# A change to a kernel

A Trainium2 kernel in raw Bass. Each change is traced through the code before it is run; then its result is given, and at the end why.

## The inputs

From the reference program:

~~~python
D_MODEL = 1024
BATCH = 1
SEQ = 256
DEPTH = 4
DEC_BATCH = 8
DEC_SEQ = 8
PAST_LEN = 2048
PAGE_SIZE = 128
N_MIXERS = 4
EPS = 1e-6
CHUNK = 128
D_A = D_MODEL
A_GROUPS = 8
A_GDIM = D_A // A_GROUPS
POOL_WINDOWS = (2, 4, 8, 16)
POOL_GROUPS = len(POOL_WINDOWS)
POOL_GDIM = D_MODEL // POOL_GROUPS
POOL_BUF = max(POOL_WINDOWS) - 1
D_C = D_MODEL
CONV_WIDTH = 31
CONV_BUF = CONV_WIDTH - 1
GDN_HEADS = 8
GDN_DK = 128
GDN_DV = 128
GDN_CONV = 4
GDN_BUF = GDN_CONV - 1
GDN_QKV = GDN_HEADS * (2 * GDN_DK + GDN_DV)
GDN_CHUNK = 64
D_FF = 2816
FFN_CONV = 3
FFN_BUF = FFN_CONV - 1
N_A = (DEPTH + 3) // 4
N_B = (DEPTH + 2) // 4
N_C = (DEPTH + 1) // 4
N_D = DEPTH // 4
kernel_name = 'hybrid_chunkmlp_pool_conformer_gdn_step'
F32 = jnp.float32
~~~

The reference program's inputs, by name, type and shape:

~~~text
x_prompt: float32 [1, 256, 1024]
x_sample: float32 [8, 8, 1024]
state_pool: float32 [1, 8, 15, 1024]
state_conv: float32 [1, 8, 30, 1024]
state_gdn_conv: float32 [1, 8, 3, 3072]
state_gdn_S: float32 [1, 8, 8, 128, 128]
state_ffn_conv: float32 [4, 8, 2, 2816]
norm_mix_g: float32 [4, 1024]
norm_ffn_g: float32 [4, 1024]
norm_final_g: float32 [1024]
a_w_in: float32 [1, 1024, 2048]
a_b_in: float32 [1, 2048]
a_ln_g: float32 [1, 1024]
a_ln_b: float32 [1, 1024]
a_w_s: float32 [1, 8, 128, 128]
a_b_s: float32 [1, 8, 128]
a_w_out: float32 [1, 1024, 1024]
b_w_grp: float32 [1, 4, 256, 256]
b_scale: float32 [1, 1024]
c_w_pw1: float32 [1, 1024, 2048]
c_b_pw1: float32 [1, 2048]
c_w_dw: float32 [1, 31, 1024]
c_b_dw: float32 [1, 1024]
c_ln_g: float32 [1, 1024]
c_ln_b: float32 [1, 1024]
c_w_pw2: float32 [1, 1024, 1024]
c_b_pw2: float32 [1, 1024]
d_w_qkv: float32 [1, 1024, 3072]
d_w_conv: float32 [1, 4, 3072]
d_w_ab: float32 [1, 1024, 16]
d_dt_bias: float32 [1, 8]
d_a_log: float32 [1, 8]
d_w_g: float32 [1, 1024, 1024]
d_o_norm_g: float32 [1, 128]
d_w_out: float32 [1, 1024, 1024]
f_w_up: float32 [4, 1024, 5632]
f_w_dw: float32 [4, 3, 2816]
f_b_dw: float32 [4, 2816]
f_w_down: float32 [4, 2816, 1024]
~~~

## The kernel

This version passes the check below. Parts that the changes do not touch are left out, as marked.

~~~python
from contextlib import ExitStack
import concourse.bass as bass
from concourse import mybir
F32 = mybir.dt.float32
F32R = mybir.dt.float32r
ACT = mybir.ActivationFunctionType
ALU = mybir.AluOpType
P = 128
D = 1024
KT = D // P
SEQ, NB, DEC = 256, 8, 8
NT = SEQ + NB * DEC
# ... lines 13 to 19 left out
CONVW = 31
PETAPS = 14
POOLW = (2, 4, 8, 16)
CHUNK = 64
CHUNKS = SEQ // CHUNK
TW = 3 * P
HEADS = 8
# ... lines 27 to 29 left out
FW, PW, CW, QW = padded(2), padded(15), padded(30), padded(3)
def _columns():
    at, out = 0, {}
# ... lines 33 to 38 left out
COL, NCOL = _columns()
# ... lines 40 to 62 left out
def padded_at(h):
    return h + SEQ
class Steps:
    def __init__(self, eng, sem):
        self.eng, self.sem, self.n, self.off = eng, sem, 0, 0
    def mark(self, ins):
        ins.then_inc(self.sem, 1)
        self.n += 1
    def wait(self, but=0):
        self.eng.wait_ge(self.sem, self.off + (self.n - but))
    def enter(self, b, first, per):
        self.at, self.per = self.n, per
        self.off = b * per
        self.n -= first * per
# ... lines 77 to 81 left out
def trunk_kernel(nc, t, out, layers=DEPTH):
    ctx = ExitStack()
    with ctx:
        def sb(name, shape, dt=F32):
            return ctx.enter_context(nc.sbuf_tensor(name, shape, dt))
        def sem(name):
            return ctx.enter_context(nc.semaphore(name))
        bank = [ctx.enter_context(nc.psum_tensor(f"bank{i}", [P, 512], F32)) for i in range(8)]
        acc = bank[:4]
        stat = bank[4]
        mixb = bank[5:8]
# ... lines 93 to 104 left out
        R = sb("R", [P, NT])
# ... lines 106 to 111 left out
        fpad = [sb(f"fpad{i}", [P, QW]) for i in range(2)]
        ftap = [sb(f"ftap{i}", [P, QW]) for i in range(2)]
        fsil = [sb(f"fsil{i}", [P, QW]) for i in range(2)]
        fst = sb("fst", [P, 24 * 24])
        fnew = sb("fnew", [P, 24 * 27])
# ... lines 117 to 120 left out
        raw_full = [sem(f"raw_full{i}") for i in range(SLOTS)]
        hi_ready, lo_ready, unit_done = sem("hi_ready"), sem("lo_ready"), sem("unit_done")
        evac = sem("psum_evacuated")
        g_hi, g_ready = sem("g_hi"), sem("g_ready")
        sq_ready, ssq_ready = sem("sq_ready"), sem("ssq_ready")
        stat_done, std_ready = sem("stat_done"), sem("std_ready")
        h_mid, h_hi, h_ready = sem("h_mid"), sem("h_hi"), sem("h_ready")
        tap_ready, sil_ready = sem("tap_ready"), sem("sil_ready")
        hist_ready, tail_ready = sem("history_ready"), sem("tail_ready")
        par_in, x_in, fst_in, mix_in = sem("par_in"), sem("x_in"), sem("fst_in"), sem("mix_in")
        consts = sem("consts")
        dve_steps = sem("dve_steps")
        ln_sum, ln_stat, ln_std = sem("ln_sum"), sem("ln_stat"), sem("ln_std")
        gelu_done = sem("gelu_done")
        v_ready, vT_done, vtok_ready, mixed = sem("v_ready"), sem("vT_done"), sem("vtok_ready"), sem("mixed")
        mix_read = sem("mix_read")
        sig_ready, z_ready, ca_done = sem("sig_ready"), sem("z_ready"), sem("ca_done")
        conv_in, pool_in = sem("conv_in"), sem("pool_in")
        diag_ready, conv_done, conv_read = sem("diag_ready"), sem("conv_done"), sem("conv_read")
        gdn_in, rows_stored, rows_in = sem("gdn_in"), sem("rows_stored"), [sem("rows_in0"), sem("rows_in1")]
# ... lines 141 to 146 stand in the diff
        scores_ready, lt_ready, qt_ready = sem("scores_ready"), sem("lt_ready"), sem("qt_ready")
        kv_scaled, tt_ready, t_turned, t_ready = sem("kv_scaled"), sem("tt_ready"), sem("t_turned"), sem("t_ready")
        lt_done, b_ready, tb_done, inv_ready = sem("lt_done"), sem("b_ready"), sem("tb_done"), sem("inv_ready")
        w_done, u_done, w_ready = sem("w_done"), sem("u_done"), sem("w_ready")
        sv_done, vs_ready, vs_turned, vns_ready = sem("sv_done"), sem("vs_ready"), sem("vs_turned"), sem("vns_ready")
        vx_ready, sdec_ready, sx_done, ss_ready = sem("vx_ready"), sem("sdec_ready"), sem("sx_done"), sem("ss_ready")
        vn_ready, ws_done, su_done, s_ready = sem("vn_ready"), sem("ws_done"), sem("su_done"), sem("s_ready")
        o_done, osq_ready, osum_done, osd_ready = sem("o_done"), sem("osq_ready"), sem("osum_done"), sem("osd_ready")
        y_ready, y_stored, fout, stored = sem("y_ready"), sem("y_stored"), sem("fout"), sem("stored")
        def col(name, i=0):
            at = COL[name] + i if isinstance(i, int) else i + COL[name]
            return par[:, at:at + 1] if isinstance(at, int) else par[:, bass.ds(at, 1)]
        def tile_of(buf, m, width=NT):
            return buf[:, m * width:(m + 1) * width] if isinstance(m, int) else buf[:, bass.ds(m * width, width)]
        def prompt(ap):
            return ap[:, 0:SEQ]
        def sample(ap, b=NB):
            return ap[:, SEQ:NT].rearrange("p (b t) -> p b t", b=b)
        def in_pad(ap, h, first, n):
# ... lines 166 to 172 stand in the diff
        wbd = M[0:64, at + 1024:at + 1536]
        bsb = M[:, at + 1536:at + 2560]
        vtok = [M[:, at + 2560 + 384 * i:at + 2560 + 384 * (i + 1)] for i in range(2)]
        hp = [M[:, PW * i:PW * (i + 1)] for i in range(2)]
        lv = [M[:, PW * (2 + i):PW * (3 + i)] for i in range(2)]
        pst = M[:, 4 * PW:4 * PW + KT * NB * 15]
        pnew = M[:, 4 * PW + KT * NB * 15:4 * PW + KT * (2 * NB + 1) * 15]
        Z3 = M[:, 0:KT * NT]
        zpad = M[:, KT * NT:KT * NT + KT * CW]
        DVETAPS = CONVW - PETAPS
# ... lines 183 to 192 left out
        qk = place(2 * HEADS * NT)
# ... lines 194 to 200 left out
        kh, kb, qh, vf, kdec = two(TW), two(TW), two(TW), two(TW), two(TW)
        LT, TT, kw = two(TW), two(TW), two(TW)
        WQ = two(2 * NT)
        VN = two(CHUNKS * P)
        VNs = [ssq[:, 0:P], ssq[:, P:2 * P]]
        vsT = two(2 * NB * DEC)
        gate = [hb[:, :] for hb in hbuf]
        cols = place(3 * 5 * HEADS)
        dc = place(8)
        rqb, rkb, gcb = ([bx[x][:, NT * i:NT * (i + 1)] for x in range(2)] for i in range(3))
        beb = [a[:, :] for a in tmp]
        Tm = [bx[x][:, 0:TW] for x in range(2)]
        VX = bx
# ... lines 214 to 219 stand in the diff
        zeroed = [a[:, NT:TW] for a in (kh + vf)] + VN + VNs + [G1, RW, sq[0][:, NT:TW], sq[1][:, NT:TW]] \
            + [f[:, 0:3] for f in fpad]
        scr_g = nc.dram_tensor("scr_g", [HEADS, 2, NT], F32).ap()
        scr_n = nc.dram_tensor("scr_n", [2 * HEADS, NT], F32).ap()
        GDN_STORED = 18 + 1 + 2 * HEADS
        ZEROS = 11 + len(zeroed)
        BETA, GC, KDEC, EG = 0, 32, 64, 96
        C_BETA, C_GC, C_KDEC, C_EG, C_BEG = (HEADS * i for i in range(5))
        def tile3(ap):
            return ap.rearrange("p (n t) -> p n t", n=3)
        def bcast(ap, n, w):
            return ap.rearrange("p (n t) -> p n t", n=1).to_broadcast([P, n, w])
        def sampled(ap, n=DEC):
            return ap.rearrange("p (b t) -> p b t", b=NB)
        G_READY, RW_READY, RN_READY, ROWS_READY = 3, 4, 5, 6
        GT_READY, RW_READY_A = 5, 7
# ... lines 236 to 241 left out
        def _(sp):
            sp.dma_start(par[:, :], t["par"]).then_inc(par_in, 16)
            sp.dma_start(X[:, :], t["x"]).then_inc(x_in, 16)
            def load(name, l, b, k):
                u = b * 4 + (START[name, l] + k)
                if not isinstance(u, int) or u >= SLOTS:
                    sp.wait_ge(lo_ready, u - (SLOTS - 1))
                arr = t[name][l] if name[0] == "f" else t[name]
                if name == "f_down":
                    a, z = PARTS[k][0] * P, PARTS[k][1] * P
                    src = arr[b, :, a:z] if isinstance(b, int) else \
                        arr[bass.ds(b, 1), :, a:z].rearrange("a p n -> (a p) n")
                else:
                    z, a = arr.shape[-1], 0
                    src = arr[b * 4 + k, :, :] if isinstance(b, int) else \
# ... lines 257 to 263 left out
            def gdn_state_stores(b):
                for x in range(2):
# ... lines 266 to 268 left out
                    for name, buf in (("gdn_Sp", Sst[x]), ("gdn_Ss", SS[x])):
                        dst = out[name][h] if isinstance(h, int) else \
                            out[name][bass.ds(h, 1), :, :].rearrange("a p n -> (a p) n")
                        sp.dma_start(dst, buf).then_inc(stored, 16)
            def gdn_pair_loads(b):
                for k in range(SLOTS):
                    load("d_vg", 3, b, k)
                if isinstance(b, int):
# ... lines 277 to 279 left out
                for x in range(2):
                    h = b * 2 + x
                    if isinstance(b, int):
# ... lines 283 to 298 left out
            for name, l, n, w in phases:
                first = 0
                if name == "a_in":
                    for k in range(SLOTS):
                        load(name, l, 0, k)
                    first = 1
# ... lines 305 to 307 left out
                if name == "d_ab":
                    sp.wait_ge(unit_done, START["d_ab", 3])
                    sp.wait_ge(fout, 48)
                    sp.dma_start(dmask, t["d_mask"]).then_inc(gdn_in, 16)
                    sp.dma_start(fst[:, :], t["d_st"]).then_inc(gdn_in, 16)
                if name == "d_vg":
                    gdn_pair_loads(0)
                    with sp.Fori(1, 4) as b:
                        gdn_pair_loads(b)
                    continue
                if name == "d_out":
# ... lines 319 to 325 stand in the diff
                    if l > 0:
                        sp.wait_ge(fout, 16 * l)
                    sp.dma_start(fst[:, 0:FT * 16], t["f_st"][l]).then_inc(fst_in, 16)
                with sp.Fori(first, n // 4) as b:
                    for k in range(SLOTS):
                        load(name, l, b, k)
                if name == "f_up":
                    if l == 0:
                        sp.wait_ge(unit_done, START["f_up", 0] + 1)
                        sp.dma_start(out["chunk_v"], V3.rearrange("p (m t) -> p m t", t=NT)[:, :, 128:NT])\
# ... lines 336 to 339 left out
                    if l == 1:
                        sp.wait_ge(unit_done, START["f_up", 1] + 1)
                        sp.dma_start(out["pool"], pnew).then_inc(stored, 16)
                        if layers > 2:
                            sp.wait_ge(stored, 32)
                            for m in range(KT):
                                sp.dma_start(in_pad(tile_of(zpad, m, CW), 30, 0, 30), t["c_st"][m])\
                                    .then_inc(conv_in, 16)
                    if l == 2:
                        sp.wait_ge(unit_done, START["f_up", 2] + 1)
                        for m in range(KT):
                            z = tile_of(zpad, m, CW)
                            sp.dma_start(out["conv_p"][m], z[:, SEQ:SEQ + 30]).then_inc(stored, 16)
                            sp.dma_start(out["conv_s"][m], in_pad(z, 30, DEC, 30)).then_inc(stored, 16)
                        if layers > 3:
                            sp.wait_ge(stored, 32 + 16 * 16)
                if name == "f_down":
                    sp.wait_ge(tail_ready, (l + 1) * FT)
                    sp.dma_start(out["ffn"][l], fnew[:, 0:FT * 18]).then_inc(fout, 16)
            for m in range(KT):
                sp.wait_ge(y_ready, m + 1)
                sp.dma_start(out["y"][:, m * NT:(m + 1) * NT], tile_of(X, m)).then_inc(y_stored, 16)
            sp.wait_ge(y_stored, 16 * KT)
            sp.wait_ge(fout, 16 * layers)
            sp.wait_ge(stored, 16 * (1, 2, 18, GDN_STORED)[layers - 1])
        @block.gpsimd
        def _(pool):
# ... lines 367 to 372 left out
            for i in range(2):
                pool.memset(fpad[i][:, :], 0.0).then_inc(consts, 1)
            def split_lo(u, k, w):
                pool.wait_ge(hi_ready, u + 1)
                if not isinstance(u, int) or u >= SLOTS:
                    pool.wait_ge(unit_done, u - (SLOTS - 1))
                pool.tensor_tensor(wlo[k][:, 0:w], raw[k][:, 0:w], whi[k][:, 0:w].bitcast(F32),
                                   ALU.subtract).then_inc(lo_ready, 1)
            def conv_body(b):
                for i in range(2):
# ... lines 383 to 387 left out
                    at = m * CONVW + (COL["c_dw"] + DVETAPS)
# ... lines 389 to 392 left out
            def gdn_pair(b):
# ... lines 394 to 408 left out
                for x in range(2):
                    h = b * 2 + x
                    pool.wait_ge(sv_done, h + 1)
                    last = sampled(eg[x][:, SEQ:NT])[:, :, DEC - 1:DEC].to_broadcast([P, NB, P])
                    pool.tensor_tensor(sampled(SS[x]), sampled(SS[x]), last, ALU.mult).then_inc(sdec_ready, 1)
# ... lines 414 to 419 left out
            for name, l, n, w in phases:
                u0, first = START[name, l], 0
                if name == "a_in":
                    for k in range(4):
                        split_lo(k, k, w)
                    first = 1
# ... lines 426 to 431 left out
                if name == "d_out":
                    first = 1
# ... lines 434 to 462 left out
        def _(pe):
            def unit(u, k, hh, hl, dst, tiles, start=True, stop=True, ready=None):
                pe.wait_ge(hi_ready, u + 1)
                pe.wait_ge(lo_ready, u + 1)
                for n, kt in enumerate(tiles):
# ... lines 468 to 473 left out
                    ins = nc.tensor.matmul(dst, wl, h, start=False, stop=stop and n == len(tiles) - 1)
# ... lines 475 to 531 left out
            def v_transposes(g):
# ... lines 533 to 535 left out
                v, dst = tile_of(V3, g), mixb[g % 2]
# ... lines 537 to 539 left out
            def position_mix(g):
# ... lines 541 to 543 left out
                vt, w, dst = vtok[g % 2], wsT[:, g * 128:(g + 1) * 128], mixb[2]
# ... lines 545 to 559 left out
            if layers > 2:
                u0 = START["c_pw1", 2]
                def conv_taps_of(m, i):
# ... lines 563 to 566 left out
                    z, at = tile_of(zpad, m, CW), padded_at(30)
                    zs = z[:, at:at + NB * 38].rearrange("p (b t) -> p b t", b=NB)
                    for part in range(2):
                        for n in range(PETAPS):
                            k = DVETAPS + n
                            src = zs[:, :, k:k + DEC] if part else z[:, k:k + SEQ]
                            dst = sample(mixb[i]) if part else prompt(mixb[i])
                            ins = nc.tensor.matmul(dst, diag[i][:, n * P:(n + 1) * P], src,
                                                   start=n == 0, stop=n == PETAPS - 1)
                    ins.then_inc(conv_done, 1)
# ... lines 577 to 592 left out
            if layers > 3:
                u0 = START["d_ab", 3]
                pe.wait_ge(evac, u0)
# ... lines 596 to 599 left out
                def l2_sum(n, i):
                    pe.wait_ge(l2sq_ready, n + 1)
                    for c in range(3):
                        at = n + 16 * c
                        dst = mixb[0][:, at:at + 1] if isinstance(at, int) else mixb[0][:, bass.ds(at, 1)]
                        ins = nc.tensor.matmul(dst, sq[i][:, c * P:(c + 1) * P], ones[:, 0:1], start=True, stop=True)
                    ins.then_inc(l2sums, 1)
                def turn(dst, src, n=3, w=P):
                    for c in range(n):
                        ins = nc.tensor.transpose(dst[0:w, c * P:(c + 1) * P], src[:, c * w:(c + 1) * w], ident[:, :])
                    return ins
                u0 = START["d_qk", 3]
                for k in range(4):
                    in_unit(u0 + k, k)
                    if k == 0:
                        pe.wait_ge(ab_v, G_READY)
                        turn(mixb[1], G1).then_inc(ab_t, 1)
                    if k == 3:
                        l2_sum(0, 0)
                pe.wait_ge(ab_a, GT_READY)
                for c in range(3):
                    ins = nc.tensor.matmul(mixb[2][:, c * P:(c + 1) * P], gT[:, c * P:(c + 1) * P],
                                           mincl[:, c * P:(c + 1) * P], start=True, stop=True)
                ins.then_inc(ab_t, 1)
                with pe.Fori(1, 4) as b:
# ... lines 625 to 631 left out
                pe.wait_ge(ab_a, RW_READY_A)
                turn(mixb[1], RW).then_inc(ab_t, 1)
                pe.wait_ge(ab_v, RN_READY)
                turn(mixb[2], rnc, w=16).then_inc(ab_t, 1)
                def gdn_pair(b):
                    u0 = START["d_vg", 3]
                    if not isinstance(b, int):
# ... lines 639 to 645 left out
                    for x in range(2):
                        h, (ba, bb, bc, bd) = b * 2 + x, bank[4 * x:4 * x + 4]
                        if x == 0:
                            pe.wait_ge(evac, b * 4 + (u0 + 4))
                            if isinstance(b, int):
                                pe.wait_ge(ab_v, ROWS_READY)
                                pe.wait_ge(std_ready, 7)
                        pe.wait_ge(kb_ready, h + 1)
                        for c in T3:
                            nc.tensor.matmul(T(ba, c, (P, P, 64)[c]), T(kh[x], c), T(kb[x], c, (P, P, 64)[c]),
                                             start=True, stop=True)
                        for c in T3:
                            ins = nc.tensor.matmul(T(bb, c, (P, P, 64)[c]), T(kh[x], c), T(qh[x], c, (P, P, 64)[c]),
# ... lines 659 to 665 stand in the diff
                        turn(bank[4 * x], TT[x]).then_inc(t_turned, 1)
                    for lev in range(5):
                        n = 3 if lev < 2 else 2
                        for x in range(2):
                            ba = bank[4 * x]
                            if lev == 0:
                                pe.wait_ge(t_ready, b * 2 + (x + 1))
                            else:
                                pe.wait_ge(inv_ready, b * 10 + (2 * (lev - 1) + x + 1))
                            for c in range(n):
                                ins = nc.tensor.matmul(T(ba, c), T(LT[x], c), T(Tm[x], c), start=True, stop=True)
                            ins.then_inc(lt_done, 1)
                        for x in range(2):
# ... lines 679 to 682 left out
                            for c in range(n):
                                ins = nc.tensor.matmul(T(bc, c), T(Bm[x], c), T(TT[x], c), start=True, stop=True)
                            if lev < 4:
                                for c in range(n):
                                    ins = nc.tensor.matmul(T(bb, c), T(TT[x], c), T(Bm[x], c), start=True, stop=True)
                            ins.then_inc(tb_done, 1)
                    for x in range(2):
                        ba, bb, bc, bd = bank[4 * x:4 * x + 4]
                        pe.wait_ge(inv_ready, b * 10 + (9 + x))
                        for c in T3:
                            w = (P, P, 64)[c]
                            ins = nc.tensor.matmul(T(ba, c, w), T(kw[x], c), T(TT[x], c, w), start=True, stop=True)
                        ins.then_inc(w_done, 1)
                        nc.tensor.matmul(T(bb, 0), T(TT[x], 0), T(vp[x], 0), start=True, stop=True).then_inc(u_done, 1)
                    for x in range(2):
# ... lines 698 to 705 left out
                        for s_ in range(NB):
                            rhs = WQ[x].rearrange("p (n t) -> p n t", n=2)[:, :, SEQ + s_ * DEC:SEQ + (s_ + 1) * DEC]
                            dst = bd[:, SEQ:TW].rearrange("p (n t) -> p n t", n=2)[:, :, s_ * DEC:(s_ + 1) * DEC]
                            nc.tensor.matmul(dst, SS[x][:, s_ * P:(s_ + 1) * P], rhs, start=s_ == 0, stop=False)
                        nc.tensor.matmul(bd[:, NT:TW], T(vp[x], 2), TT[x][:, SEQ:NT], start=False, stop=True)\
                            .then_inc(sv_done, 1)
                    for c in range(1, CHUNKS):
# ... lines 713 to 725 left out
                        for x in range(2):
# ... lines 727 to 730 left out
                            ins = nc.tensor.matmul(bd[:, lo:lo + CHUNK], T(VN[x], c), QT[x][:, lo:lo + CHUNK],
# ... lines 732 to 736 left out
                            if c == CHUNKS - 1:
                                ins.then_inc(o_done, 1)
# ... lines 739 to 757 left out
        def _(act):
            def split_hi(u, full, k, w):
                act.wait_ge(raw_full[k], full)
                if not isinstance(u, int) or u >= SLOTS:
                    act.wait_ge(unit_done, u - (SLOTS - 1))
                nc.scalar.activation(whi[k][:, 0:w], raw[k][:, 0:w], ACT.Copy).then_inc(hi_ready, 1)
# ... lines 764 to 772 left out
            def separate(index):
                if not isinstance(index, int):
                    act.wait_ge(par_in, 16)
# ... lines 776 to 799 left out
            def up_body(l, b, first=False, last=False):
                u0, h0 = START["f_up", l], htile(l, True)
                for i in range(2):
# ... lines 803 to 811 left out
                    nc.scalar.activation(mixb[i][:, 0:FW - 2], mixb[i][:, 0:FW - 2], ACT.Silu,
                                         bias=col("f", j * 4 + (l * FT * 4 + 3))).then_inc(sil_ready, 1)
                    new = tile_of(fnew, j, 18).rearrange("p (b t) -> p b t", b=NB + 1)
                    nc.scalar.activation(new, tails(fpad[i], 2), ACT.Copy).then_inc(tail_ready, 1)
# ... lines 816 to 848 left out
            for n in range(16):
# ... lines 850 to 852 left out
                act.wait_ge(evac, n + 1)
                nc.scalar.activation(tile_of(V3 if n < 8 else U3, n % 8), tmp[n % 2][:, :],
                                     ACT.Gelu_apprx_tanh, bias=col("a_b", (8 + n) % 16)).then_inc(gelu_done, 1)
            std(ln_stat, 2, ln_std)
            for g in range(KT):
# ... lines 858 to 860 left out
                nc.scalar.activation(vtok[g % 2][:, 0:256], mixb[g % 2][:, 0:256], ACT.Copy)
                nc.scalar.activation(vtok[g % 2][0:64, 256:384], mixb[g % 2][0:64, 256:384], ACT.Copy)\
# ... lines 863 to 874 left out
            if layers > 2:
                u0 = START["c_pw1", 2]
                def glu_body(b, first=False):
                    for i in range(2):
                        m = b * 2 + i
                        ahead(u0, b, 2 * i, UNIT)
                        if first and i == 0:
                            std(stat_done, 5, std_ready)
                        ahead(u0, b, 2 * i + 1, UNIT)
                        act.wait_ge(evac, b * 4 + (u0 + 2 * i + 2))
                        separate(m)
                        nc.scalar.activation(tmb[i][:, :], tmb[i][:, :], ACT.Sigmoid,
                                             bias=col("c_b1", m * 2 + 1)).then_inc(sig_ready, 1)
                glu_body(0, True)
                with act.Fori(1, 3) as b:
# ... lines 890 to 892 left out
                for m in range(KT):
                    h0 = htile(2, False)
                    act.wait_ge(ca_done, m + 1)
                    act.wait_ge(h_ready, h0 + m - 1)
                    nc.scalar.activation(hbuf[m % 2][:, :], tmp[m % 2][:, :], ACT.Silu,
                                         scale=col("c_lg", m), bias=col("c_lb", m)).then_inc(h_mid, 1)
                    hidden_hi(h0 + m, m, m % 2)
                out_phase("c_pw2", 2)
                ffn(2)
            if layers > 3:
                for q in range(4):
                    ahead(START["d_ab", 3], 0, q, 0)
# ... lines 905 to 926 stand in the diff
                act.wait_ge(ab_v, 2)
                nc.scalar.activation(KD[:, 0:NT], KD[:, 0:NT], ACT.Exp, scale=-1.0).then_inc(ab_a, 1)
                act.wait_ge(ab_a, 2)
# ... lines 930 to 938 stand in the diff
                    split_hi(u0 + k, 16 * (u0 // 4 + 1), k, UNIT)
                act.wait_ge(ab_v, RW_READY)
                nc.scalar.activation(RW[EG:EG + 32, 0:NT], G1[EG:EG + 32, 0:NT], ACT.Exp).then_inc(ab_a, 1)
                nc.scalar.activation(RW[KDEC:KDEC + 32, 0:NT], KD[KDEC:KDEC + 32, 0:NT], ACT.Exp).then_inc(ab_a, 1)
                act.wait_ge(l2sums, 16)
                ns = mixb[0][:, 0:48].rearrange("p (c two) -> p c two", two=2)
                rs = rnc.rearrange("p (c two) -> p c two", two=2)
                nc.scalar.activation(rs[:, :, 0], ns[:, :, 0], ACT.Sqrt, scale=float(P), bias=dc[:, 1:2]).then_inc(ab_a, 1)
                nc.scalar.activation(rs[:, :, 1], ns[:, :, 1], ACT.Sqrt, bias=eps[:, 0:1]).then_inc(ab_a, 1)
                act.wait_ge(ab_t, 3)
                nc.scalar.activation(cols.rearrange("p (n f h) -> p n f h", n=3, f=5)[:, :, 0:4, :],
                                     mixb[1][:, 0:TW].rearrange("p (n f h) -> p n f h", n=3, f=4)[:, :, :, 0:HEADS],
                                     ACT.Copy).then_inc(ab_a, 1)
                def gdn_pair(b):
                    u0 = START["d_vg", 3]
                    for x in range(2):
                        h = b * 2 + x
                        act.wait_ge(conv_taps, h + 17)
                        nc.scalar.activation(fsil[x][:, 0:QW - 3], ftap[x][:, 0:QW - 3], ACT.Tanh).then_inc(tanh_ready, 1)
                        act.wait_ge(evac, b * 4 + (u0 + 2 * x + 2))
                        nc.scalar.activation(gtanh[x], gate[x], ACT.Tanh).then_inc(tanh_ready, 1)
# ... lines 960 to 964 left out
                    for x in range(2):
                        act.wait_ge(t_turned, b * 2 + (x + 1))
                        nc.scalar.activation(Tm[x], bank[4 * x][:, 0:TW], ACT.Copy).then_inc(t_ready, 1)
                    for k in range(4):
                        split_hi(b * 4 + (u0 + 4 + k), b * 16 + 16 * (u0 // 4 + 2), k, UNIT)
                    for x in range(2):
                        act.wait_ge(w_done, b * 2 + (x + 1))
                        nc.scalar.activation(WQ[x][:, NT:2 * NT], bank[4 * x][:, 0:NT], ACT.Copy, scale=-1.0)\
# ... lines 973 to 983 left out
                with act.Fori(1, 4) as b:
# ... lines 985 to 990 left out
        def _(dve):
            S = Steps(dve, dve_steps)
            vec = nc.vector
            def hidden_lo(t_, kt, i):
                dve.wait_ge(h_hi, t_ + 1)
                vec.tensor_tensor(tile_of(Hl, kt), hbuf[i][:, :], tile_of(Hh, kt).bitcast(F32),
                                  ALU.subtract).then_inc(h_ready, 1)
            def residual(e, m, i, first):
# ... lines 999 to 1006 left out
                else:
                    dve.wait_ge(ssq_ready, m + e * KT)
                    vec.tensor_tensor(ssq[:, :], ssq[:, :], sq[i][:, 0:NT], ALU.add).then_inc(ssq_ready, 1)
            def factor(ready, value):
                dve.wait_ge(ready, value)
                S.mark(vec.reciprocal(R[:, :], sd[:, :]))
                S.wait()
# ... lines 1014 to 1017 left out
            def up_front(l, j, u, i):
                at, n = padded_at(2), FW - 2
                fp, ft = fpad[i], mixb[i]
                dve.wait_ge(unit_done, u + 1)
                dve.wait_ge(hist_ready, j + (l * FT + 1))
                S.mark(vec.tensor_tensor(fp[:, 2:at], prompt(acc[2 * i]), prompt(R), ALU.mult))
                vec.tensor_tensor(in_pad(fp, 2, 2, DEC), sample(acc[2 * i]), sample(R), ALU.mult).then_inc(evac, 1)
                dve.wait_ge(evac, u + 1)
                S.wait()
                w = j * 4 + l * FT * 4
                S.mark(vec.tensor_scalar(ft[:, 0:n], fp[:, 0:n], col("f", w), None, ALU.mult))
                S.wait()
                S.mark(vec.scalar_tensor_tensor(out=ft[:, 0:n], in0=fp[:, 1:n + 1], scalar=col("f", w + 1),
                                                in1=ft[:, 0:n], op0=ALU.mult, op1=ALU.add))
                S.wait()
                vec.scalar_tensor_tensor(out=ft[:, 0:n], in0=fp[:, 2:n + 2], scalar=col("f", w + 2),
                                         in1=ft[:, 0:n], op0=ALU.mult, op1=ALU.add).then_inc(tap_ready, 1)
            def up_mid(l, j, i):
                dve.wait_ge(sil_ready, j + (l * FT + 1))
                dve.wait_ge(evac, j * 2 + (START["f_up", l] + 2))
                at, h_ = padded_at(2), mixb[i]
# ... lines 1039 to 1149 left out
            if layers > 1:
# ... lines 1151 to 1153 left out
                h0, at = htile(1, False), padded_at(15)
                for m in range(KT):
# ... lines 1156 to 1163 left out
                    S.wait()
                    new = tile_of(pnew, m, 135)
# ... lines 1166 to 1168 left out
                    while size <= w:
                        dst = lv[n % 2]
                        S.mark(vec.tensor_tensor(dst[:, size - 1:PW], src[:, size - 1:PW],
                                                 src[:, size - 1 - size // 2:PW - size // 2], ALU.add))
                        S.wait()
# ... lines 1174 to 1181 left out
                    S.wait()
# ... lines 1183 to 1189 left out
            if layers > 2:
                factor(std_ready, 5)
                u0, at = START["c_pw1", 2], padded_at(30)
                dve.wait_ge(conv_in, 16 * KT)
                dve.wait_ge(consts, 11)
                def glu_body(b, first=False):
                    for i in range(2):
                        m = b * 2 + i
                        u = b * 4 + (u0 + 2 * i)
                        dve.wait_ge(unit_done, u + 1)
                        if not first:
                            dve.wait_ge(z_ready, m - 1)
                        vec.tensor_tensor(tmp[i][:, :], acc[2 * i][:, 0:NT], R[:, :], ALU.mult).then_inc(evac, 1)
                        dve.wait_ge(unit_done, u + 2)
                        vec.tensor_tensor(tmb[i][:, :], acc[2 * i + 1][:, 0:NT], R[:, :], ALU.mult).then_inc(evac, 1)
                        dve.wait_ge(sig_ready, m + 1)
                        z = tile_of(zpad, m, CW)
                        zs = z[:, at:at + NB * 38].rearrange("p (b t) -> p b t", b=NB)
                        S.mark(vec.scalar_tensor_tensor(out=z[:, 30:at], in0=prompt(tmp[i]), scalar=col("c_b1", m * 2),
                                                        in1=prompt(tmb[i]), op0=ALU.add, op1=ALU.mult))
                        vec.scalar_tensor_tensor(out=zs[:, :, 30:38], in0=sample(tmp[i]), scalar=col("c_b1", m * 2),
                                                 in1=sample(tmb[i]), op0=ALU.add, op1=ALU.mult).then_inc(z_ready, 1)
                        dve.wait_ge(z_ready, m + 1)
                        S.wait()
                        o = tile_of(Z3, m)
                        for k in range(DVETAPS):
                            w = col("c_dw", m * CONVW + k)
                            parts = ((prompt(o), z[:, k:k + SEQ]), (sample(o), zs[:, :, k:k + DEC]))
                            for dst, src in parts:
                                if k == 0:
                                    ins = vec.tensor_scalar(dst, src, w, col("c_bdw", m), ALU.mult, ALU.add)
                                else:
                                    S.wait(1)
                                    ins = vec.scalar_tensor_tensor(out=dst, in0=src, scalar=w, in1=dst,
                                                                   op0=ALU.mult, op1=ALU.add)
                                S.mark(ins)
                        if not (first and i == 0):
                            conv_sum(m - 1, 1 - i)
                def conv_sum(m, i):
                    dve.wait_ge(conv_done, m + 1)
                    S.wait()
                    z = tile_of(Z3, m)
                    vec.tensor_tensor(z, z, mixb[i][:, 0:NT], ALU.add).then_inc(conv_read, 1)
                    dve.wait_ge(conv_read, m + 1)
                    layernorm_sum(m, isinstance(m, int) and m == KT - 1, z)
                glu_body(0, True)
                with dve.Fori(1, 4) as b:
                    S.enter(b, 1, 2 * (2 + 2 * DVETAPS))
# ... lines 1238 to 1245 left out
                for m in range(KT):
                    if m >= 2:
                        dve.wait_ge(h_mid, h0 + m - 1)
                    vec.tensor_tensor(tmp[m % 2][:, :], tile_of(Z3, m), R[:, :], ALU.mult).then_inc(ca_done, 1)
                    if m >= 1:
                        hidden_lo(h0 + m - 1, m - 1, (m - 1) % 2)
                hidden_lo(h0 + 7, 7, 1)
                out_phase("c_pw2", 2, lambda m, ps, x: vec.scalar_tensor_tensor(
                    out=x, in0=ps, scalar=col("c_b2", m), in1=x, op0=ALU.add, op1=ALU.add))
                ffn(2)
            if layers > 3:
                factor(std_ready, 7)
# ... lines 1258 to 1264 stand in the diff
                dve.wait_ge(evac, START["d_ab", 3] + 4)
                vec.tensor_scalar(XG[:, 0:NT], AB[:, 0:NT], col("d_dt"), None, ALU.add).then_inc(ab_v, 1)
# ... lines 1267 to 1273 stand in the diff
                    S.wait()
# ... lines 1275 to 1282 stand in the diff
                    new = tile_of(fnew, st, 27)
                    S.mark(vec.tensor_copy(new[:, 0:3], fp[:, SEQ:SEQ + 3]))
                    S.mark(vec.tensor_copy(sampled(new[:, 3:27]), in_pad(fp, 3, DEC, 3)))
                    for c in range(1, 4):
                        S.wait(2 if c == 1 else 0)
                        ins = vec.scalar_tensor_tensor(out=ft[:, 0:n], in0=fp[:, c:n + c], scalar=col("d_cw", st * 4 + c),
                                                       in1=ft[:, 0:n], op0=ALU.mult, op1=ALU.add)
# ... lines 1290 to 1296 stand in the diff
                    rest = [a[:, at:at + NB * 11].rearrange("p (b t) -> p b t", b=NB)[:, :, 0:DEC]
# ... lines 1298 to 1319 stand in the diff
                for a, n, w in ((0, CHUNKS, CHUNK), (SEQ, NB, DEC)):
                    g = G1[:, a:a + n * w].rearrange("p (n t) -> p n t", n=n)
                    S.mark(vec.tensor_tensor(KD[:, a:a + n * w].rearrange("p (n t) -> p n t", n=n),
# ... lines 1323 to 1333 stand in the diff
                S.mark(vec.tensor_copy(RN[0:16, 0:NT], mixb[2][0:16, 0:NT]))
                dve.wait_ge(ab_a, 10)
                S.wait()
                c3 = tile3(cols)
                vec.tensor_tensor(c3[:, :, C_BEG:C_BEG + HEADS], c3[:, :, C_BETA:C_BETA + HEADS],
                                  c3[:, :, C_EG:C_EG + HEADS],
# ... lines 1340 to 1345 stand in the diff
                        return c3[:, :, name + h:name + h + 1] if isinstance(h, int) else c3[:, :, bass.ds(h + name, 1)]
# ... lines 1347 to 1366 stand in the diff
                            k_ = h + (c * 5 * HEADS + C_GC)
                            sc = cols[:, k_:k_ + 1] if isinstance(h, int) else cols[:, bass.ds(k_, 1)]
                            ins = vec.tensor_scalar(dec[x][:, a:z], gcb[x][:, a:z], sc, 0.0, ALU.subtract, ALU.min)
                            if c < 2:
                                S.mark(ins)
                        ins.then_inc(diff_ready, 1)
                    for x in range(2):
                        h, (ba, bb, bc, bd) = b * 2 + x, bank[4 * x:4 * x + 4]
                        dve.wait_ge(kk_done, h + 1)
                        dve.wait_ge(decay_ready, h + 1)
                        S.wait()
# ... lines 1378 to 1381 left out
                        for dst, src, name in ((vp[x], bd, C_BETA), (kw[x], bc, C_BEG), (kdec[x], bc, C_KDEC)):
                            ins = vec.tensor_tensor(tile3(dst), tile3(src[:, 0:TW]), column(name, h).to_broadcast([P, 3, P]),
                                                    ALU.mult)
                            if name == C_KDEC:
                                ins.then_inc(kv_scaled, 1)
                            else:
                                S.mark(ins)
                    for x in range(2):
# ... lines 1390 to 1392 left out
                        S.wait()
# ... lines 1394 to 1409 left out
                    for c in range(CHUNKS):
# ... lines 1411 to 1418 left out
                        for x in range(2):
# ... lines 1420 to 1423 left out
                            else:
                                at = c * CHUNK + CHUNK - 1
                                dve.wait_ge(s_ready, b * 8 + (2 * (c - 1) + x + 1))
                                vec.scalar_tensor_tensor(out=Sst[x], in0=Sst[x], scalar=eg[x][:, at:at + 1], in1=bc[:, 0:P],
                                                         op0=ALU.mult, op1=ALU.add).then_inc(s_ready, 1)
                        for x in range(2):
                            h = b * 2 + x
                            if c == 0:
                                dve.wait_ge(sv_done, h + 1)
                                vec.tensor_copy(vsT[x], bank[4 * x + 3][:, SEQ:TW]).then_inc(vs_ready, 1)
# ... lines 1434 to 1448 left out
                    for x in range(2):
# ... lines 1450 to 1452 left out
                        S.wait()
# ... lines 1454 to 1557 left out
def lay_in(r):
    import numpy as np
    def whole(a, shape):
        return np.ascontiguousarray(a).reshape(shape).astype(np.float32, copy=False)
    y = r["y"].reshape(P, KT, NT).transpose(2, 1, 0).reshape(NT, D)
    cv = r["chunk_v"].transpose(2, 1, 0).reshape(192, D)
# ... lines 1564 to 1590 left out
~~~

## The check

Each version is built for the chip and then run in the instruction-level simulator with its race detector on. The run must end, and the outputs must be finite and agree with the reference within bounds. A version can fail by a data race, a semaphore race, a deadlock, NaN or inf, wrong values, a read of memory that it has not written, or a refusal by the build. The simulator fills memory that was never written with NaN and refuses most reads of bytes that still belong to an earlier tile.

## Change 1, to the kernel above

~~~diff
--- before.py
+++ after.py
@@ -141,6 +141,7 @@
         states_in = [sem("states_in0"), sem("states_in1")]
         conv_taps, tanh_ready, silu_ready = sem("conv_taps"), sem("tanh_ready"), sem("silu_ready")
         l2sq_ready, l2sums = sem("l2sq_ready"), sem("l2sums")
+        qk_ready, qk_hist, qk_tail = sem("qk_ready"), sem("qk_history"), sem("qk_tail")
         ab_v, ab_a, ab_t = sem("ab_vector"), sem("ab_scalar"), sem("ab_tensor")
         kq_ready, kb_ready, qe_ready, eg_ready = sem("kq_ready"), sem("kb_ready"), sem("qe_ready"), sem("eg_ready")
         diff_ready, decay_ready, kk_done, kv_turned = sem("diff_ready"), sem("decay_ready"), sem("kk_done"), sem("kv_turned")
@@ -166,7 +167,7 @@
             at = padded_at(h)
             return ap[:, at:at + NB * (h + DEC)].rearrange("p (b t) -> p b t", b=NB)[:, :, first:first + n]
         def tails(ap, h):
-            return ap[:, SEQ:SEQ + (NB + 1) * (h + DEC)].rearrange("p (b t) -> p b t", b=NB + 1)[:, :, 0:h]
+            return ap[:, SEQ - DEC:SEQ - DEC + (NB + 1) * (h + DEC)].rearrange("p (b t) -> p b t", b=NB + 1)[:, :, DEC:DEC + h]
         V3, U3 = M[:, 0:KT * NT], M[:, KT * NT:2 * KT * NT]
         at = 2 * KT * NT
         wsT = M[:, at:at + 1024]
@@ -214,6 +215,7 @@
         Bm, vp = kb, qh
         dec, QT, eg = fsil, [a[:, 0:NT] for a in ftap], tmb
         gtanh = [a[:, 0:NT] for a in sq]
+        ftq = [stat[:, 0:QW], mixb[1][:, 0:QW]]
         AB, XG, G1, RW, RN = kh[0], kh[1], LT[0], LT[1], TT[0]
         gT, KD = TT[1], kw[0]
         rnc = kw[1][:, 0:48]
@@ -319,7 +321,8 @@
                     for k in range(SLOTS):
                         load(name, l, 0, k)
                     first = 1
-                    sp.wait_ge(silu_ready, 24)
+                    sp.wait_ge(silu_ready, 8)
+                    sp.wait_ge(qk_tail, 16)
                     sp.dma_start(out["gdn_conv"], fnew[:, :]).then_inc(stored, 16)
                     gdn_state_stores(3)
                 if name == "f_up":
@@ -659,7 +662,7 @@
                                                    start=True, stop=True)
                         ins.then_inc(kk_done, 1)
                         turn(bc, kh[x])
-                        pe.wait_ge(silu_ready, h + 17)
+                        pe.wait_ge(silu_ready, h + 1)
                         turn(bd, vf[x]).then_inc(kv_turned, 1)
                     for x in range(2):
                         pe.wait_ge(tt_ready, b * 2 + (x + 1))
@@ -905,22 +908,35 @@
                 std(stat_done, 7, std_ready)
                 u0 = START["d_qk", 3]
                 def square(n, i):
-                    act.wait_ge(silu_ready, n + 1)
-                    if not isinstance(n, int) or n >= 2:
-                        act.wait_ge(l2sums, n - 1)
                     separate(n)
                     nc.scalar.activation(sq[i][:, 0:NT], tile_of(qk, n), ACT.Square).then_inc(l2sq_ready, 1)
-                def qk_body(b, first=False):
+                def qk_history(n, st, i):
+                    nc.scalar.activation(in_pad(fpad[i], 3, 0, 3), sampled(tile_of(fst, st, 24)),
+                                         ACT.Copy).then_inc(qk_hist, 1)
+                def qk_body(b, first=False, last=False):
                     for k in range(4):
                         n, i = b * 4 + k, k % 2
-                        act.wait_ge(conv_taps, n + 1)
-                        nc.scalar.activation(fsil[i][:, 0:QW - 3], ftap[i][:, 0:QW - 3], ACT.Tanh).then_inc(tanh_ready, 1)
+                        st = b * 6 + (k // 2 * 3 + k % 2)
+                        if not first or k:
+                            act.wait_ge(qk_ready, n)
+                            if not isinstance(n, int) or n >= 3:
+                                act.wait_ge(l2sums, n - 2)
                         split_hi(b * 4 + (u0 + k + 3), b * 16 + 16 * ((u0 + k + 3) // 4 + 1), (k + 3) % 4, UNIT)
                         if not first or k:
                             square(n - 1, 1 - i)
-                        if first and k == 1:
+                        if first and k == 0:
                             act.wait_ge(ab_t, 1)
                             nc.scalar.activation(gT, mixb[1][:, 0:TW], ACT.Copy).then_inc(ab_a, 1)
+                        act.wait_ge(conv_taps, n + 1)
+                        separate(n)
+                        at = padded_at(3)
+                        rest = ftq[i][:, at:at + NB * 11].rearrange("p (b t) -> p b t", b=NB)[:, :, 0:DEC]
+                        nc.scalar.activation(prompt(tile_of(qk, n)), ftq[i][:, 0:SEQ], ACT.Silu)
+                        nc.scalar.activation(sample(tile_of(qk, n)), rest, ACT.Silu).then_inc(qk_ready, 1)
+                        new = tile_of(fnew, st, 27).rearrange("p (b t) -> p b t", b=NB + 1)
+                        nc.scalar.activation(new, tails(fpad[i], 3), ACT.Copy).then_inc(qk_tail, 1)
+                        if not (last and k >= 2):
+                            qk_history(n + 2, st + 3, i)
                 act.wait_ge(consts, ZEROS)
                 act.wait_ge(ab_v, 1)
                 nc.scalar.activation(RW[0:32, 0:NT], AB[0:32, 0:NT], ACT.Sigmoid).then_inc(ab_a, 1)
@@ -930,9 +946,16 @@
                 nc.scalar.activation(KD[:, 0:NT], KD[:, 0:NT], ACT.Ln, bias=ones[:, 0:1]).then_inc(ab_a, 1)
                 nc.scalar.activation(dc[:, 0:1], col("d_al"), ACT.Exp).then_inc(ab_a, 1)
                 split_hi(u0 + 2, 16 * (u0 // 4 + 1), 2, UNIT)
+                act.wait_ge(gdn_in, 32)
+                act.wait_ge(fout, 48)
+                qk_history(0, 0, 0)
+                qk_history(1, 1, 1)
                 qk_body(0, True)
-                with act.Fori(1, 4) as b:
+                with act.Fori(1, 3) as b:
                     qk_body(b)
+                qk_body(3, last=True)
+                act.wait_ge(qk_ready, 16)
+                act.wait_ge(l2sums, 14)
                 square(15, 1)
                 u0 = START["d_vg", 3]
                 for k in range(3, 4):
@@ -1258,7 +1281,8 @@
                 dve.wait_ge(consts, ZEROS)
                 dve.wait_ge(gdn_in, 32)
                 cw = par[:, COL["d_cw"]:COL["d_cw"] + 96]
-                S.mark(vec.tensor_scalar(cw, cw, 0.5, None, ALU.mult))
+                cv = cw.rearrange("p (h j c) -> p h j c", j=3, c=4)[:, :, 2, :]
+                S.mark(vec.tensor_scalar(cv, cv, 0.5, None, ALU.mult))
                 S.mark(vec.memset(dc[:, 1:2], P * EPS))
                 dve.wait_ge(unit_done, START["d_ab", 3] + 4)
                 vec.tensor_tensor(AB[:, 0:NT], acc[0][:, 0:NT], R[:, :], ALU.mult).then_inc(evac, 4)
@@ -1267,7 +1291,26 @@
                 dve.wait_ge(ab_v, 1)
                 vec.scalar_tensor_tensor(out=KD[:, 0:NT], in0=XG[:, 0:NT], scalar=-1.0, in1=XG[:, 0:NT],
                                          op0=ALU.mult, op1=ALU.max).then_inc(ab_v, 1)
-                def conv_front(u, k, i, st, between=None):
+                def qk_front(u, n, k, i, st):
+                    at, w = padded_at(3), QW - 3
+                    fp, ft = fpad[i], ftq[i][:, 0:w]
+                    dve.wait_ge(unit_done, u + 1)
+                    dve.wait_ge(qk_hist, n + 1)
+                    if isinstance(n, int) and n == 1:
+                        dve.wait_ge(ab_a, GT_READY)
+                    S.mark(vec.tensor_tensor(fp[:, 3:at], prompt(acc[k]), prompt(R), ALU.mult))
+                    vec.tensor_tensor(in_pad(fp, 3, 3, DEC), sample(acc[k]), sample(R), ALU.mult).then_inc(evac, 1)
+                    dve.wait_ge(evac, u + 1)
+                    S.wait()
+                    S.mark(vec.tensor_scalar(ft, fp[:, 0:w], col("d_cw", st * 4), None, ALU.mult))
+                    for c in range(1, 4):
+                        S.wait()
+                        ins = vec.scalar_tensor_tensor(out=ft, in0=fp[:, c:w + c], scalar=col("d_cw", st * 4 + c),
+                                                       in1=ft, op0=ALU.mult, op1=ALU.add)
+                        if c < 3:
+                            S.mark(ins)
+                    ins.then_inc(conv_taps, 1)
+                def v_front(u, k, i, st):
                     at, n = padded_at(3), QW - 3
                     fp, ft = fpad[i], ftap[i]
                     dve.wait_ge(unit_done, u + 1)
@@ -1275,8 +1318,6 @@
                     S.mark(vec.tensor_copy(in_pad(fp, 3, 0, 3), sampled(tile_of(fst, st, 24))))
                     S.mark(vec.tensor_tensor(fp[:, 3:at], prompt(acc[k]), prompt(R), ALU.mult))
                     vec.tensor_tensor(in_pad(fp, 3, 3, DEC), sample(acc[k]), sample(R), ALU.mult).then_inc(evac, 1)
-                    if between:
-                        between()
                     dve.wait_ge(evac, u + 1)
                     S.wait()
                     S.mark(vec.tensor_scalar(ft[:, 0:n], fp[:, 0:n], col("d_cw", st * 4), None, ALU.mult))
@@ -1290,7 +1331,7 @@
                         if c < 3:
                             S.mark(ins)
                     ins.then_inc(conv_taps, 1)
-                def silu_out(n, i, dst):
+                def silu_out(i, dst):
                     at = padded_at(3)
                     S.mark(vec.scalar_tensor_tensor(out=prompt(dst), in0=fsil[i][:, 0:SEQ], scalar=1.0,
                                                     in1=ftap[i][:, 0:SEQ], op0=ALU.add, op1=ALU.mult))
@@ -1298,22 +1339,16 @@
                             for a in (fsil[i], ftap[i])]
                     vec.scalar_tensor_tensor(out=sample(dst), in0=rest[0], scalar=1.0, in1=rest[1],
                                              op0=ALU.add, op1=ALU.mult).then_inc(silu_ready, 1)
-                def qk_body(b, first=False):
+                def qk_body(b):
                     u0 = START["d_qk", 3]
                     for k in range(4):
-                        n = b * 4 + k
-                        def last_silu():
-                            dve.wait_ge(tanh_ready, n)
-                            silu_out(n - 1, 1 - k % 2, tile_of(qk, n - 1))
-                        conv_front(b * 4 + (u0 + k), k, k % 2, b * 6 + (k // 2 * 3 + k % 2),
-                                   None if first and k == 0 else last_silu)
+                        qk_front(b * 4 + (u0 + k), b * 4 + k, k, k % 2, b * 6 + (k // 2 * 3 + k % 2))
                 dve.wait_ge(ab_a, 4)
                 S.mark(vec.scalar_tensor_tensor(out=KD[:, 0:NT], in0=XG[:, 0:NT], scalar=0.0, in1=KD[:, 0:NT],
                                                 op0=ALU.max, op1=ALU.add))
                 S.wait()
                 vec.tensor_scalar(G1[:, 0:NT], KD[:, 0:NT], dc[:, 0:1], -1.0, ALU.mult, ALU.mult).then_inc(ab_v, 1)
-                dve.wait_ge(fout, 48)
-                qk_body(0, True)
+                qk_body(0)
                 dve.wait_ge(ab_t, 2)
                 S.mark(vec.tensor_copy(G1[:, 0:NT], mixb[2][:, 0:NT]))
                 S.wait()
@@ -1323,11 +1358,9 @@
                                              g[:, :, w - 1:w].to_broadcast([P, n, w]), g, ALU.subtract))
                 vec.tensor_copy(RW[GC:GC + 32, 0:NT], G1[GC:GC + 32, 0:NT]).then_inc(ab_v, 1)
                 with dve.Fori(1, 4) as b:
-                    S.enter(b, 1, 4 * 8)
+                    S.enter(b, 1, 4 * 4)
                     qk_body(b)
                 S.leave(1, 3)
-                dve.wait_ge(tanh_ready, 16)
-                silu_out(15, 1, tile_of(qk, 15))
                 dve.wait_ge(ab_a, 9)
                 vec.reciprocal(rnc, rnc).then_inc(ab_v, 1)
                 dve.wait_ge(ab_t, 4)
@@ -1340,6 +1373,7 @@
                                   ALU.mult).then_inc(ab_v, 1)
                 dve.wait_ge(ab_v, ROWS_READY)
                 dve.wait_ge(rows_stored, 48)
+                dve.wait_ge(qk_tail, 16)
                 def gdn_pair(b):
                     u0 = START["d_vg", 3]
                     def column(name, h):
@@ -1347,20 +1381,20 @@
                     for x in range(2):
                         h = b * 2 + x
                         st = b * 6 + (x * 3 + 2)
-                        conv_front(b * 4 + (u0 + 2 * x), 2 * x, x, st)
+                        v_front(b * 4 + (u0 + 2 * x), 2 * x, x, st)
                         dve.wait_ge(unit_done, b * 4 + (u0 + 2 * x + 2))
                         vec.scalar_tensor_tensor(out=gate[x], in0=acc[2 * x + 1][:, 0:NT], scalar=0.5, in1=R[:, :],
                                                  op0=ALU.mult, op1=ALU.mult).then_inc(evac, 1)
                     for x in range(2):
                         h = b * 2 + x
-                        dve.wait_ge(tanh_ready, b * 4 + (16 + 2 * (x + 1)))
-                        silu_out(None, x, vf[x])
+                        dve.wait_ge(tanh_ready, b * 4 + 2 * (x + 1))
+                        silu_out(x, vf[x])
                         S.mark(vec.scalar_tensor_tensor(out=gate[x], in0=gtanh[x], scalar=1.0, in1=gate[x],
                                                         op0=ALU.add, op1=ALU.mult))
                         dve.wait_ge(rows_in[x], b * 48 + 48)
                         S.mark(vec.tensor_tensor(kh[x][:, 0:NT], tile_of(qk, h * 2 + 1), rkb[x], ALU.mult))
                         vec.tensor_tensor(qh[x][:, 0:NT], tile_of(qk, h * 2), rqb[x], ALU.mult).then_inc(kq_ready, 1)
-                        dve.wait_ge(silu_ready, h + 17)
+                        dve.wait_ge(silu_ready, h + 1)
                         S.wait()
                         for c in range(3):
                             a, z = c * P, min((c + 1) * P, NT)
~~~

### Trace

1. Hunks in order.
 - Three semaphores: `qk_ready`, `qk_hist`, `qk_tail`.
 - `tails` starts DEC columns earlier and picks `DEC:DEC + h`.
 - `ftq` names `stat` (bank 4) and `mixb[1]` (bank 6).
 - SP waits `silu_ready` 8 and `qk_tail` 16 before storing `fnew`.
 - PE waits `silu_ready` at h+1.
 - ScalarE takes over q/k history, Silu and tails. `gT` moves to k=0. The last body is unrolled as `qk_body(3, last=True)`.
 - VectorE halves only the v taps, gets `qk_front`, keeps `v_front`, loses the q/k `silu_out`, counts 4*4 steps, and waits `qk_tail` 16 before the pairs.
 - Tanh and silu thresholds lose their 16.

2. `tails`. For h=3 the slice is 248 to 248+9*11=347, and QW = 3+256+88 = 347, so it fits; the old start would have reached 355. Block 0 gives columns 256..258, the last three prompt values. Block 1 gives 267..269, the last three of the sample block that begins at 259. For h=2 the slice is 248..338, block 0 gives 256..257, and block 1 gives 266..267, the same bytes as before. The target `tile_of(fnew, st, 27)` as 9 by 3 matches the old 0:3 and 3:27.

3. Does the Silu view stay in range? `ftq` has 347 columns of a 512-column bank, and `ft` writes 0..343. The view `at:at + NB * 11` is 259..346, and the columns read end at 259+77+7=343, all written. Tap input `fp[:, c:w + c]` ends at 346. Columns 0..2 are zeroed under `consts`, history comes from `qk_history`, the rest from the two multiplies. No unwritten byte is read.

4. Operand rules. The accumulating tap has `in0` in SBUF and `in1=ft` in PSUM, so one PSUM tensor input, which the Trainium skill's PSUM page allows. Output is fp32. ScalarE may read PSUM. The v view `(h j c)` is 8*3*4=96 and gives [P,8,4].

5. Arithmetic. Before, all taps were halved and (tanh+1)*half gave silu. Now q/k taps are whole and use `ACT.Silu`. For v, st = b*6+x*3+2 = 3h+2, exactly j=2, still halved. q/k st uses j=0,1. The history for n+2: k=0 goes 0 to 3, k=1 goes 1 to 4, k=2 goes 3 to 6, k=3 goes 4 to 7, the next body's first two. Correct.

6. First trips. `ab_a`: Sigmoid 1, Exp 2, Ln 3, `d_al` Exp 4. VectorE needs 4, then makes G1 with `ab_v` 3. ScalarE splits u0+2, waits `gdn_in` 32 and `fout` 48, and raises `qk_hist` to 2. SP issues those loads at `d_ab`, ahead of these units, so they arrive. At k=0 ScalarE splits u0+3 (needs unit u0 done), then waits `ab_t` 1. PE gives that after unit u0 and G_READY; both are independent of `conv_taps`. `gT` makes `ab_a` 5. VectorE n=0 needs unit u0 and `qk_hist` 1; n=1 also needs `ab_a` 5. Silu 0 raises `qk_ready` 1, and history 2 raises `qk_hist` 3.

7. Is there a cycle at n=3? ScalarE waits `l2sums` 1. PE supplies it after unit u0+3, whose split came at k=0, and after `l2sq_ready` 1 from `square(0)` at k=1. Closed. VectorE's wait on `ab_t` 2 follows four fronts; the fourth needs `qk_hist` 4, given in body n=1. PE needs `ab_a` 5, already there. The `l2sums` n-2 wait before `square(n-1)` is the old n-1 rule with n shifted by one. Middle n=6 waits `l2sums` 4 and the unit for n=6 was split at n=3. The loop lines of PE are left out, but their pacing is unchanged. After the last body: `qk_ready` 16, `l2sums` 14, the same threshold `square(15)` had.

8. Reuse of `fpad[i]` and `ftq[i]`. Front n+2 waits `qk_hist` n+3. On ScalarE that history follows Silu n and the tail copy of n, and the queue is strict FIFO, with the increment on completion. ScalarE itself waited `conv_taps` n+1 before overwriting the history columns, so VectorE's taps had finished reading. For n=14,15 no history is issued, and `v_front` is guarded by `dve.wait_ge(qk_tail, 16)`.

9. Bank collisions. VectorE writes one of banks 4 and 6 while ScalarE reads the other; step 8 keeps the same one apart. Bank 4: `factor(std_ready, 7)` precedes front 0, so the statistic read has ended. Bank 6: PE's G1 turn and ScalarE's `gT` read come before n=1 through GT_READY. The later `turn(mixb[1], RW)` waits `ab_a` 7, reached only by the Exps after all Silus. In the pairs PE writes bank 4 after `kb_ready`, downstream of the VectorE wait on `qk_tail` 16. `mixb[0]` and `mixb[2]` are not in `ftq`.

10. Who now writes `qk`? ScalarE, in M, where zpad lay. SP issues `gdn_in` after `sp.wait_ge(stored, 32 + 16 * 16)`, and ScalarE waits `gdn_in` 32, so those stores have ended. Readers: `square` waits `qk_ready` n; VectorE's `kh` and `qh` reads follow `qk_tail` 16, which comes after both Silu writes. `fnew` is written after `fout` 48. SP's final store is after v (8) and q/k (16) tails; v tails precede `silu_ready`.

11. Step counts. `qk_front` marks the prompt multiply, the first tap and c=1,2: 4, times 4 fronts = 16 = `4 * 4`. `enter` at b=1 subtracts 16 and adds 16. `S.wait()` before each tap covers its predecessor. `v_front` and `silu_out` keep their marks, so the pair loop's hidden count stands.

12. Renumbering. Each pair adds four `tanh_ready`: b=0 waits 2 and 4, b=3 waits 14 and 16. `silu_ready` runs 1..8 against h+1. `conv_taps` still counts q/k, so `h + 17` holds. Hidden lines of GpSimd and ScalarE might use the old numbers; they are not printed and not guessed at. `sq` as `gtanh` is safe after `l2sums` 16. `fsil` and `ftap` are merely idle through q/k.

13. Removed waits. `square` lost its `silu_ready` and `l2sums` waits; both call sites restore them, the first body at k=1,2 needing no `l2sums` since `sq` has two buffers and `square(0)`, `square(1)` are the first users. The unrolled `qk_body(3)` has integer indices; its split values are 48+16*((u0+k+3)//4+1), unchanged.

14. Weighing: no fault was found. The riskiest new access is VectorE writing `ftq[1]` in bank 6 beside the G1 transpose and `gT`; `dve.wait_ge(ab_a, GT_READY)` closes it at the start and RW_READY_A at the end. The remaining doubt lies in unprinted waits. The forecast is a pass.

Verdict before the run: it passes the check (chance of passing: 84 in 100).

### Result

The version passed the check. It also gave the right result on a Trainium2 chip.

## Why change 1 passed

A near version failed with a data race:

~~~text
PsumBankConflict: PSUM bank conflict (core 0): PE WRITE(bank5) and the earlier Activation READ(bank5) both use PSUM bank 5, partitions 0-31, and nothing orders them: the earlier instruction is Activation instruction #763 and engine PE is only synchronized with Activation instructions through #761.
Prior Instruction I-9050 : ACT Activation out=[dt.float32@M_set+576:[[10984, 128], [1, 64]]] in=[dt.float32@bank5_set+323:[[512, 128], [11, 8], [1, 8]], 0, 1, 0] func=ActivationFunctionType.Silu  update:S[qk_ready]++1
[cut]
~~~

From that version to this one:

~~~diff
--- before.py
+++ after.py
@@ -216,5 +216,5 @@
         dec, QT, eg = fsil, [a[:, 0:NT] for a in ftap], tmb
         gtanh = [a[:, 0:NT] for a in sq]
-        ftq = [stat[:, 0:QW], mixb[0][:, 64:64 + QW]]
+        ftq = [stat[:, 0:QW], mixb[1][:, 0:QW]]
         AB, XG, G1, RW, RN = kh[0], kh[1], LT[0], LT[1], TT[0]
         gT, KD = TT[1], kw[0]
@@ -925,4 +925,7 @@
                         if not first or k:
                             square(n - 1, 1 - i)
+                        if first and k == 0:
+                            act.wait_ge(ab_t, 1)
+                            nc.scalar.activation(gT, mixb[1][:, 0:TW], ACT.Copy).then_inc(ab_a, 1)
                         act.wait_ge(conv_taps, n + 1)
                         separate(n)
@@ -935,7 +938,4 @@
                         if not (last and k >= 2):
                             qk_history(n + 2, st + 3, i)
-                        if first and k == 1:
-                            act.wait_ge(ab_t, 1)
-                            nc.scalar.activation(gT, mixb[1][:, 0:TW], ACT.Copy).then_inc(ab_a, 1)
                 act.wait_ge(consts, ZEROS)
                 act.wait_ge(ab_v, 1)
@@ -1297,4 +1297,6 @@
                     dve.wait_ge(unit_done, u + 1)
                     dve.wait_ge(qk_hist, n + 1)
+                    if isinstance(n, int) and n == 1:
+                        dve.wait_ge(ab_a, GT_READY)
                     S.mark(vec.tensor_tensor(fp[:, 3:at], prompt(acc[k]), prompt(R), ALU.mult))
                     vec.tensor_tensor(in_pad(fp, 3, 3, DEC), sample(acc[k]), sample(R), ALU.mult).then_inc(evac, 1)
~~~

The riskiest spot is the PSUM home of the odd q/k taps. `ftq` puts them in `mixb[1]`, bank 6, which PE writes for the G1 transpose and ScalarE reads for `gT`. VectorE's first write there, at n=1, waits `dve.wait_ge(ab_a, GT_READY)`, value 5, which only the `gT` copy reaches. That copy stands at k=0, before ScalarE's wait for the taps of n=1, so no cycle forms. PE returns to bank 6 with `turn(mixb[1], RW)`, after `ab_a` 7, issued behind every Silu.

The near version had `mixb[0][:, 64:64 + QW]`, bank 5. Its named read starts at 323 = 64 + 259, and its output offset 576 = 320 + 256, so it is the sample Silu of n=1. The PE write is likely `l2_sum(0, 0)`, which writes columns 0, 16 and 32 of bank 5. It waits for `square(0)`, issued just before that tile's two Silus, which fits "only synchronized with Activation instructions through #761". Disjoint columns do not help: the message and the skill's PSUM page judge by bank and partitions. Here `ftq` avoids bank 5, so the l2 sums meet no Silu. Dropping the new wait or leaving the copy at k=1 was not run.

The trace in hindsight. The forecast was right. Step 9 decided it, with steps 6 to 8 for the cycle and reuse.

Step 6 is false in "needs unit u0 done": the split waits `unit_done` at u0 + 3 - 3 = u0, which unit u0-1 reaches; unit u0 gives u0 + 1.

Step 10 is only half right in "where zpad lay": the message's offset 576 puts `qk` at the start of M, so tiles 0 to 7 lie over Z3 and 8 to 15 reach beyond column 2560, where zpad starts.

Step 13 is false in "are the first users": `residual` code already reads `sq[i][:, 0:NT]`; they are the first only in this phase.

Step 12 left unprinted thresholds open, and steps 7 and 11 leaned on unprinted PE pacing and pair marks; the pass settles these for the checker, and the chip gave the right result.

To carry over. When an intermediate moves into a PSUM bank, list every engine's accesses to that whole bank over the phase, however disjoint the columns, and check that a wait added to guard its first write is met by an instruction issued before the other engine waits on that write.
